# A change to a kernel

A Trainium2 kernel in Tile. Each change is traced through the code before it is run; then its result is given, and at the end why.

## The inputs

From the reference program:

~~~python
D_MODEL = 1024
BATCH = 1
SEQ = 512
DEPTH = 2
N_A_LAYERS = DEPTH // 2
N_B_LAYERS = DEPTH - N_A_LAYERS
LRU_WIDTH = D_MODEL
LRU_BLOCKS = 8
LRU_BLOCK_W = LRU_WIDTH // LRU_BLOCKS
CONV_WIDTH = 4
LRU_C = 8.0
HEAD_DIM = 128
Q_HEADS = D_MODEL // HEAD_DIM
KV_HEADS = 2
Q_PER_KV = Q_HEADS // KV_HEADS
DILATION_GROUPS = ((128, 1), (512, 4), (2048, 16))
N_GROUPS = len(DILATION_GROUPS)
ATT_BLOCK = 128
ROPE_DIM = HEAD_DIM // 4
ROPE_THETA = 500000.0
FFN_HIDDEN = -(-8 * D_MODEL // (3 * 256)) * 256
EPS = 1e-6
NEG_INF = -1e30
kernel_name = "yoco_rglru_dilated_swa_hybrid"
_drawn_inputs = setup_inputs
def setup_inputs(seed: int = 0) -> dict:
    key = jax.random.key(seed)
    ks = jax.random.split(key, 32)
    def nrm(k, shape, fan_in):
        return jax.random.normal(k, shape, jnp.float32) * (fan_in ** -0.5)
    def gain(k, shape):
        return 1.0 + 0.05 * jax.random.normal(k, shape, jnp.float32)
    def bias(k, shape):
        return 0.01 * jax.random.normal(k, shape, jnp.float32)
    nA, nB = N_A_LAYERS, N_B_LAYERS
    a8 = jax.random.uniform(ks[9], (nA, LRU_WIDTH), jnp.float32, 0.9, 0.999)
    a0 = a8 ** (1.0 / LRU_C)
    lam = jnp.log(a0) - jnp.log1p(-a0)
    return {
        "x": jax.random.normal(ks[0], (BATCH, SEQ, D_MODEL), jnp.float32),
        "positions": jnp.broadcast_to(jnp.arange(SEQ, dtype=jnp.int32)[None, :], (BATCH, SEQ)),
        "a_norm": gain(ks[1], (nA, D_MODEL)),
        "a_w_in": nrm(ks[2], (nA, D_MODEL, 2 * LRU_WIDTH), D_MODEL),
        "a_conv_w": nrm(ks[3], (nA, CONV_WIDTH, LRU_WIDTH), CONV_WIDTH),
        "a_conv_b": bias(ks[4], (nA, LRU_WIDTH)),
        "a_gate_a_w": nrm(ks[5], (nA, LRU_BLOCKS, LRU_BLOCK_W, LRU_BLOCK_W), LRU_BLOCK_W),
        "a_gate_a_b": bias(ks[6], (nA, LRU_WIDTH)),
        "a_gate_x_w": nrm(ks[7], (nA, LRU_BLOCKS, LRU_BLOCK_W, LRU_BLOCK_W), LRU_BLOCK_W),
        "a_gate_x_b": bias(ks[8], (nA, LRU_WIDTH)),
        "a_lambda": lam,
        "a_w_out": nrm(ks[10], (nA, LRU_WIDTH, D_MODEL), LRU_WIDTH),
        "a_ffn_norm": gain(ks[11], (nA, D_MODEL)),
        "a_ffn_w_in": nrm(ks[12], (nA, D_MODEL, 2 * FFN_HIDDEN), D_MODEL),
        "a_ffn_w_out": nrm(ks[13], (nA, FFN_HIDDEN, D_MODEL), FFN_HIDDEN),
        "kv_norm": gain(ks[14], (D_MODEL,)),
        "w_kv": nrm(ks[15], (D_MODEL, N_GROUPS * 2 * KV_HEADS * HEAD_DIM), D_MODEL),
        "k_norm": gain(ks[16], (N_GROUPS, HEAD_DIM)),
        "b_norm": gain(ks[17], (nB, D_MODEL)),
        "b_w_q": nrm(ks[18], (nB, D_MODEL, N_GROUPS * Q_HEADS * HEAD_DIM), D_MODEL),
        "b_q_norm": gain(ks[19], (nB, N_GROUPS, HEAD_DIM)),
        "b_w_o": nrm(ks[20], (nB, Q_HEADS * HEAD_DIM, D_MODEL), Q_HEADS * HEAD_DIM),
        "b_ffn_norm": gain(ks[21], (nB, D_MODEL)),
        "b_ffn_w_in": nrm(ks[22], (nB, D_MODEL, 2 * FFN_HIDDEN), D_MODEL),
        "b_ffn_w_out": nrm(ks[23], (nB, FFN_HIDDEN, D_MODEL), FFN_HIDDEN),
    }
def setup_inputs(seed=0):
    import zlib
    import numpy as np
    out = dict(_drawn_inputs(seed))
    spreads = {}
    factors = {'a_gate_a_b': 8.0,
     'a_gate_x_b': 8.0,
     'kv_norm': 6.101,
     'k_norm': 8.0,
     'b_norm': 8.0,
     'b_q_norm': 8.0,
     'b_ffn_norm': 7.789}
    for name, (base, spread) in spreads.items():
        noise = np.random.default_rng([zlib.crc32(name.encode()), seed]).standard_normal(out[name].shape)
        drawn = base * np.exp(spread * noise) if base else spread * noise
        out[name] = __import__('jax').numpy.asarray(drawn.astype(out[name].dtype))
    for name, factor in factors.items():
        out[name] = (out[name] * factor).astype(out[name].dtype)
    return out
~~~

## The kernel

This version passes the check below. Parts that the changes do not touch are left out, as marked.

~~~python
import itertools
import math
import numpy as np
import concourse.bass as bass
from concourse import mybir
F32 = mybir.dt.float32
F32R = mybir.dt.float32r
BF16 = mybir.dt.bfloat16
I32 = mybir.dt.int32
AF = mybir.ActivationFunctionType
ALU = mybir.AluOpType
PSUM = bass.MemoryType.PSUM
D = 1024
T = 512
KB = 8
HID = 2816
HB = HID // 128
EPS = 1e-6
NEG = 1e30
MAGIC = 12582912.0
INV_FREQ = [1.0, 0.44036659598350525, 0.1939227432012558, 0.08539710193872452,
            0.03760603070259094, 0.016560440883040428, 0.007292664609849453,
# ... lines 23 to 25 left out
MIDDLE = "S1.T1 GA.B11 GB.B21 L S2.T2 O O S3.T3 O S4.B22 O UB.T4"
ORDERS = ["GA.B11 GB.B21 O S1.T1 S2.T2 O S3.T3 S4.B22 UB.T4", MIDDLE, MIDDLE, MIDDLE,
          "S1.T1 GA.B11 GB.B21 L S2.T2 O S3.T3 S4.B22 UB.T4 O O L O"]
C_AN, C_AF, C_KV, C_BN, C_BF, C_CB, C_GA, C_GX, C_LAM, C_CW = [8 * i for i in range(10)]
N_PAR = C_CW + 32
def _three(v):
    a = round(v * 512.0) / 512.0
    b = round((v - a) * 2097152.0) / 2097152.0
    return a, b, v - a - b
def behind(tc, inst, f):
    tc.add_manual_dep(inst.ins, f.ins.name, mybir.DependencyInfo(
        mybir.DependencyClass.NoSync, mybir.DependencyReason.DATA), reason="order")
class Pool:
    def __init__(self, pool):
        self.pool = pool
    def tile(self, shape, dtype, **k):
        n = shape[-1]
        step = 64 // (2 if dtype == BF16 else 4)
        if math.prod(shape[1:]) % step:
            n = -(-n // step) * step
        return self.pool.tile([*shape[:-1], n], dtype, **k)[..., :shape[-1]]
class Stream:
    def __init__(self, tc, nc, pool, pieces, ahead_load, ahead_split):
        self.tc, self.nc, self.pool, self.pieces = tc, nc, pool, pieces
        self.al, self.asp = ahead_load, ahead_split
        self.raw, self.parts = {}, {}
        self.nl = self.ns = self.cut = 0
        self.hold, self.gate = {}, {}
    def _load(self, i):
# ... lines 55 to 57 left out
        r = self.pool.tile([128, 1024], F32, name=f"wr{i}", tag="wr", bufs=2)
        if len(ap.shape) == 3:
            self.raw[i] = (r, ap.shape[1] * ap.shape[2])
            def load():
                a = self.nc.sync.dma_start(r.rearrange("q (b c) -> q b c", b=ap.shape[1]), ap)
                if i in self.gate:
                    behind(self.tc, a, self.gate[i])
# ... lines 65 to 69 left out
    def _cuts(self, i, w):
        return [slice(0, 256), slice(256, 512), slice(512, 1024)] if i < self.cut else [slice(0, w)]
    def _split(self, i):
        nc = self.nc
        hi = self.pool.tile([128, 1024], F32R, name=f"wh{i}", tag="wh")
        lo = self.pool.tile([128, 1024], F32R, name=f"wl{i}", tag="wl")
# ... lines 76 to 79 left out
        def do(c):
            with self.tc.high_priority():
                nc.scalar.copy(hi[:, c], r[:, c])
                kind = self.pieces[i][1]
                if kind == "dma":
                    nc.scalar.mul(lo[:, c], r[:, c], -1.0)
                    nc.gpsimd.dma_start(lo[:, c], self.pieces[i][0][:, c], accum_op=ALU.add)
                else:
                    eng = nc.gpsimd if kind == "pool" else nc.vector
                    a = eng.tensor_tensor(lo[:, c], r[:, c], hi[:, c].bitcast(F32), ALU.subtract)
                    if i in self.hold:
                        behind(self.tc, a, self.hold[i])
        return [lambda c=c: do(c) for c in self._cuts(i, w)]
    def start(self, n, *queues):
        self.cut = self.nl = self.ns = n
        self.queues = queues
        loads, splits = zip(*[(self._load(i), self._split(i)) for i in range(n)])
        return [[x[j] for x in y] for y in (loads, splits) for j in range(3)]
    def load_to(self, i):
        while self.nl < min(len(self.pieces), i + 1):
            for step in self._load(self.nl):
                step()
            self.nl += 1
    def prefetch(self, i):
        n = len(self.pieces)
        self.load_to(i + self.al)
        while self.ns < min(n, i + self.asp + 1):
            for step in self._split(self.ns):
                step()
            self.ns += 1
    def get(self, i):
        self.prefetch(i)
        return self.parts.pop(i)
def trunk(tc, A, out):
    nc = tc.nc
    V, S, G, PE = nc.vector, nc.scalar, nc.gpsimd, nc.tensor
    def mm3(ps, w, x, first, last, on=False):
        (wh, wl), (xh, xl) = w, x
        PE.matmul(ps, wh, xh, start=first, stop=False, skip_group_check=on)
        PE.matmul(ps, wh, xl, start=False, stop=False, skip_group_check=on)
        PE.matmul(ps, wl, xh, start=False, stop=last, skip_group_check=on)
    pieces = []
    def add_pieces(aps, kind="", but=0):
        start = len(pieces)
        pieces.extend((a, "" if but and i % but == 0 else kind) for i, a in enumerate(aps))
        return start
    lru_order = [8, 9, 10, 11, 12, 13, 14, 15, 0, 1, 2, 3, 4, 5, 6, 7]
# ... lines 127 to 130 left out
    class Ffn:
        def __init__(self, wi, wo, gain):
            self.gain = gain
            self.wi, self.wo = A[wi], A[wo]
            self.split = None
            self.steps = []
            for j in range(2):
                self.steps += [("plain", j, b, add_pieces([self.wi[b]])) for b in (j, HB + j)]
            for q, names in enumerate(ORDERS):
                waiting = list(range(0, 8, 2 if q else 4))
                for name in names.split():
                    if name == "O":
# ... lines 143 to 145 left out
                        else:
                            w = self.wo[m:m + 4, :, :256]
                        self.steps.append(("out", q, m, add_pieces([w.rearrange("b q c -> q b c")])))
                    elif name == "L":
                        self.steps.append(("parts",))
                    else:
                        first = len(pieces)
                        for kk in range(2):
                            pieces.append((None, lambda hi, lo, *a: self.split(*a, hi, lo), q, name, kk))
                        self.steps.append(("product", q, name, first))
            self.last = [add_pieces([self.wo[m][:, 128 * (HB - 4):128 * HB]]) for m in range(8)]
        def part(self, u, q, k, i):
            b = (HB if u else 0) + 2 + 4 * q + 2 * i
            return self.wi[b:b + 2, :, 512 * k:512 * k + 512].rearrange("b q c -> q b c")
# ... lines 160 to 164 left out
    with tc.tile_pool(name="keep", bufs=1) as kp, tc.tile_pool(name="wts", bufs=3) as wp, \
            tc.tile_pool(name="ps", bufs=1, space=PSUM) as pp:
        kp, wp = Pool(kp), Pool(wp)
        ws = Stream(tc, nc, wp, pieces, 2, 1)
        rotation = itertools.cycle(["mm", "mm", "mm", "X"])
        def bank(tag=None, name="ps"):
            tag = tag or next(rotation)
            return pp.tile([128, 512], F32, name=name, tag=tag, bufs={"mm": 3, "PT": 2}.get(tag, 1))
        h = [kp.tile([128, T], F32, name=f"h{k}") for k in range(KB)]
        xhs, xls = (kp.tile([128, KB * T], F32R, name=n).rearrange("q (k t) -> q k t", k=KB) for n in ("xh", "xl"))
        xh, xl = ([x[:, k] for k in range(KB)] for x in (xhs, xls))
        par = kp.tile([128, 128], F32, name="par")[:, :N_PAR]
        ident = kp.tile([128, 128], F32, name="ident")
        ones = kp.tile([128, 128], F32, name="ones")
        ones_r = kp.tile([128, 128], F32R, name="ones_r")
        ssum = kp.tile([128, T], F32, name="ssum")
        def run(steps):
            for step in steps:
                step()
        G.memset(ones, 1.0)
        load_a, load_b, load_c, *splits = ws.start(2, nc.scalar)
        nc.sync.dma_start(par, A["par"])
        run(load_a)
# ... lines 188 to 194 left out
        def rsqrt(v, pool, tag):
            w = v.shape[-1]
            y = pool.tile([128, w], F32, name=tag + "y", tag=tag + "y")
            a = pool.tile([128, w], F32, name=tag + "a", tag=tag + "a")
# ... lines 199 to 208 left out
        def split(src, gain, hi, lo):
            a = S.activation(hi, src, AF.Copy, scale=gain)
            V.scalar_tensor_tensor(lo, src, gain, hi.bitcast(F32), ALU.mult, ALU.subtract)
            return a
        def halve(src, hi, lo, eng=None):
            S.copy(hi, src)
            (eng or V).tensor_tensor(lo, src, hi.bitcast(F32), ALU.subtract)
        def squares(k, pool, tag="sq", bufs=1):
            if k == 0:
                S.activation(ssum, h[0], AF.Square)
            else:
                sq = pool.tile([128, T], F32, name="sq", tag=tag, bufs=bufs)
                S.activation(sq, h[k], AF.Square)
                return V.tensor_add(ssum, ssum, sq)
        def gain(c, k):
            return par[:, c + k:c + k + 1]
        def mean_squares(pool, views, tag):
            ps = bank("O")
            for j, v in enumerate(views):
                PE.matmul(ps[:, j:j + 1], v, ones[:, 0:1], start=True, stop=True)
            v = pool.tile([128, len(views)], F32, name=tag + "v", tag=tag + "v")
            V.tensor_scalar(v, ps[:, :len(views)], 1.0 / D, EPS, ALU.mult, ALU.add)
            return v, rsqrt(v, pool, tag)
        def norm_factors(pool):
            return mean_squares(pool, [ssum[:, 128 * n:128 * n + 128] for n in range(4)], "nr")[1]
        def diagonals(dh, dl, r):
            for n in range(4):
                c = slice(128 * n, 128 * n + 128)
                V.tensor_scalar(dh[:, c], ident, r[:, n:n + 1], None, ALU.mult)
                a = V.scalar_tensor_tensor(dl[:, c], ident, r[:, n:n + 1], dh[:, c].bitcast(F32),
                                           ALU.mult, ALU.subtract)
            return a
        def spread(dh, dl, rb, copy):
            ps = bank("O")
            PE.matmul(ps, ones_r, dh, start=True, stop=False)
            PE.matmul(ps, ones_r, dl, start=False, stop=True)
            copy(rb, ps)
            return rb
        def norm_rows(pool, r, hold):
            dh, dl = (pool.tile([128, T], F32R, name=n, tag="q", bufs=3) for n in ("dgh", "dgl"))
            ws.hold[hold] = diagonals(dh, dl, r)
            return spread(dh, dl, pool.tile([128, T], F32, name="rb", bufs=1), V.tensor_copy)
        def out_proj(p0, nk, per, act_h, act_l, after):
            i = p0
            for m in range(8):
                ps = bank()
                parts = []
                for k in range(nk):
                    if k % per == 0:
                        parts = ws.get(i)
                        i += 1
                    c = (k % per) * 128
                    mm3(ps, (parts[0][:, c:c + 128], parts[1][:, c:c + 128]), (act_h[k], act_l[k]), k == 0, k == nk - 1)
                after(m, ps)
        with tc.tile_pool(name="lru", bufs=2) as lp, \
                tc.tile_pool(name="few", bufs=2) as ls:
            lp = Pool(lp)
            small = Pool(ls)
            warm = lp.tile([128, T], F32, name="warm", tag="y", bufs=4).bitcast(BF16)[:, :T]
# ... lines 268 to 271 left out
            with tc.high_priority():
                lam = par[:, C_LAM:C_LAM + 8]
                sp4, nsp8 = (small.tile([128, 8], F32, name=n, bufs=1) for n in ("sp4", "nsp8"))
                l1 = small.tile([128, 8], F32, name="l1", bufs=1)
                l2 = small.tile([128, 8], F32, name="l2", bufs=1)
                l3 = small.tile([128, 8], F32, name="l3", bufs=1)
# ... lines 278 to 300 left out
            def in_block(i, tag=None, between=None, at=5):
                ps = bank(tag)
                wh, wl = ws.get(i)
                for k in range(KB):
                    c = slice(128 * k, 128 * k + 128)
                    mm3(ps, (wh[:, c], wl[:, c]), (xh[k], xl[k]), k == 0, k == KB - 1)
                    if k == at and between:
                        between()
                return ps
            parts = [ws.get(0), ws.get(1)]
            first = [bank(), bank()]
            for k in range(KB):
# ... lines 313 to 315 left out
            with tc.high_priority():
                for k in range(KB):
                    ws.hold[3] = squares(k, lp, "q", 3)
            norm = []
            def soon(fn, *args):
                with tc.high_priority():
                    norm.append(fn(*args))
# ... lines 323 to 326 left out
            gwh, gwl = ([lp.tile([128, 1024], F32R, name=f"{n}{i}", bufs=1) for i in range(2)] for n in ("gwh", "gwl"))
            for g in range(2):
                raw = lp.tile([128, 1024], F32, name="gwr", tag="rate", bufs=4)
                nc.sync.dma_start(raw, A["gates"][g])
                S.copy(gwh[g], raw)
                behind(tc, V.tensor_tensor(gwl[g], raw, gwh[g].bitcast(F32), ALU.subtract), ws.hold[4])
            def perm(t):
                return t.rearrange("q (n i p) -> q n p i", n=4, i=32, p=4)
            def mine(t):
                return t.rearrange("q (n p i) -> q n p i", n=4, p=4, i=32)
            hgh = [lp.tile([128, T], F32R, name=f"hgh{k}", bufs=1) for k in range(KB)]
            hgl = [None] * KB
            gated = [lp.tile([128, T], F32, name=f"gated{k}", bufs=1) for k in range(KB)]
            rate, tau, runs, done = [None] * 4, [None] * 4, [], []
            def act_order(inst):
                for f in runs:
                    behind(tc, inst, f)
            def end_run():
                runs[:], done[:] = done, []
            def x_block(b, ps):
                xp = lp.tile([128, 640], F32, name="xp", bufs=2)[:, :T + 4]
                G.memset(xp[:, 0:3], 0.0)
                V.tensor_tensor(perm(xp[:, 3:3 + T]), mine(ps), mine(rb), ALU.mult)
                xc = lp.tile([128, T], F32, name="xc", bufs=5)
# ... lines 351 to 358 left out
            def x_parts(b, xc):
                parts = [lp.tile([128, T], F32R, name=n) for n in ("xch", "xcl")]
                with tc.high_priority():
                    halve(xc, *parts)
                return b, xc, parts
            def x_gates(b, xc, parts):
                c = slice(128 * b, 128 * b + 128)
                pr, pi = bank("SO"[b % 2]), bank("PT")
                for g, ps in enumerate((pr, pi)):
                    mm3(ps, (gwh[g][:, c], gwl[g][:, c]), parts, True, True)
                sl = slice(T * (b % 2), T * (b % 2) + T)
                if b % 2 == 0:
                    rate[b // 2] = lp.tile([128, 2 * T], F32, name="rate", bufs=4)
                    tau[b // 2] = lp.tile([128, 2 * T], F32, name="tau", bufs=4)
                r = rate[b // 2][:, sl]
                act_order(S.activation(r, pr, AF.Sigmoid, bias=gain(C_GA, b)))
                ig = lp.tile([128, T], F32, name="ig")
                act_order(S.activation(ig, pi, AF.Sigmoid, bias=gain(C_GX, b)))
                done.append(S.activation(tau[b // 2][:, sl], r, AF.Tanh, scale=sp4[:, b:b + 1]))
                V.tensor_tensor(gated[b], ig, xc, ALU.mult)
            def decays(half):
                end_run()
                for b in range(4 * half, 4 * half + 4):
                    a = rate[b // 2][:, T * (b % 2):T * (b % 2) + T]
                    done.append(S.activation(a, a, AF.Exp, scale=nsp8[:, b:b + 1]))
                    act_order(done[-1])
                end_run()
                for t in tau[2 * half:2 * half + 2]:
                    done.append(S.activation(t, t, AF.Sqrt))
                    act_order(done[-1])
                end_run()
            def recur(b):
                a, t = (x[b // 2][:, T * (b % 2):T * (b % 2) + T] for x in (rate, tau))
                V.scalar_tensor_tensor(gated[b], a, 1.0, gated[b], ALU.add, ALU.mult)
                V.tensor_tensor(gated[b], gated[b], t, ALU.mult)
                V.tensor_tensor_scan(gated[b], a, gated[b], 0.0, ALU.mult, ALU.add)
            def y_block(b, ps):
                y = lp.tile([128, T], F32, name="y", bufs=4)
                V.tensor_tensor(y, ps, rb, ALU.mult)
                return b, y
            def y_gate(b, y):
                z = lp.tile([128, T], F32, name="z", tag="xc", bufs=5)
                act_order(S.activation(perm(z), mine(y), AF.Gelu_apprx_tanh))
                V.tensor_tensor(z, z, gated[b], ALU.mult)
                hgl[b] = lp.tile([128, T], F32R, name="hgl", tag=f"gated{b}", bufs=1)
                halve(z, hgh[b], hgl[b])
            xs, ys, decayed, ready = [], [], [], 0
            ws.asp = 2
            for i, m in enumerate(lru_order):
                ps = first.pop(0) if first else in_block(p_in + i)
                if i in (5, 6, 8, 9):
                    for _ in range(2):
                        b = xs[0][0]
                        x_gates(*xs.pop(0))
                    if b % 4 == 3:
                        decays(b // 4)
                        decayed += range(b - 3, b + 1)
                        ready += 1
                if m < 8:
                    ys.append(y_block(m, ps))
                else:
                    xs.append(x_block(m - 8, ps))
                if i in (3, 5, 6, 8):
                    xs[:2] = [x_parts(*x) for x in xs[:2]]
                if i not in (6, 9):
                    for b in decayed[:2]:
                        recur(decayed.pop(0))
                while ys and ready == 2 and ys[0][0] < 8 - len(decayed):
                    y_gate(*ys.pop(0))
            ws.asp = 1
            def end_a(m, ps):
                V.tensor_tensor(mine(h[m]), mine(h[m]), perm(ps), ALU.add)
                split(h[m], gain(C_AF, m), xh[m], xl[m])
                squares(m, lp, "q", 3)
            for ms in ((0, 1), *((m,) for m in range(2, 8))):
                parts = [ws.get(p_aout + m) for m in ms]
                first = [bank() for m in ms]
                for k in range(KB):
                    c = slice(128 * k, 128 * k + 128)
                    for ps, (wh, wl) in zip(first, parts):
                        mm3(ps, (wh[:, c], wl[:, c]), (hgh[k], hgl[k]), k == 0, k == KB - 1)
                for m, ps in zip(ms, first):
                    end_a(m, ps)
        def by_time(t):
            return t.rearrange("q (t a i) -> q a t i", t=4, a=4)
        def in_turn(t):
            return t.rearrange("q (a t i) -> q a t i", t=4, a=4)
        class Temps:
            def __init__(self, pool):
                self.pool = pool
            def tile(self, shape, dtype, name, **k):
                t = self.pool.tile([128, 2 * T], dtype, name=name, tag="e", bufs=N_TMP)
                return t[:, :shape[1]] if len(shape) == 2 else t.rearrange("q (i t) -> q i t", i=2)
        def swiglu(fp, p, after, meanwhile=iter(())):
            ws.asp, ws.al = 2, 4
            temps = Temps(fp)
            def chunk():
                return [fp.tile([128, 4, T], F32R, name=n, bufs=1) for n in ("gh", "gl")]
            homes = {n: [x[:, 4 * k:4 * k + 4, 256 * t:256 * t + 256] for x in (xhs, xls)]
                     for n, k, t in (("B11", 0, 0), ("B21", 1, 0), ("B22", 1, 1), ("T4", 0, 1))}
            sums = [fp.tile([128, 4, T], F32R, name=f"T{i}", bufs=1) for i in range(1, 4)]
            for i, x in enumerate(sums):
                homes[f"T{i + 1}"] = [x[:, 2 * w:2 * w + 2].rearrange("q a (b t) -> q (a b) t", b=2) for w in range(2)]
            chunks = {}
            def pair_tile(name="e"):
                return temps.tile([128, 2, T], F32, name=name)
            def turn_tile():
                return fp.tile([128, 16, 4, 32], F32, name="wt", bufs=1)
            def quarters(x):
                return x.rearrange("q a (b t) -> q (a b) t", b=2)
            d = turn_tile().rearrange("q a b i -> q (a b i)").rearrange("q (w k t) -> q w k t", w=2, k=4)
            d0, d1 = (d[:, i] for i in range(2))
            x22, t = (quarters(pair_tile(n)) for n in ("x22", "t"))
            late = slice(256, 512)
            def differences(k, dst):
                for i in range(4):
                    x = h[4 * k + i]
                    V.tensor_tensor(dst[:, i], x[:, 0:256], x[:, late], ALU.subtract)
            def gained(dst, src, k):
                for i in range(4):
                    S.activation(dst[:, i], src(i), AF.Copy, scale=gain(p.gain, 4 * k + i))
            def combine(dst, src, x, op):
                for i in range(4):
                    V.scalar_tensor_tensor(dst[:, i], src(i), gain(p.gain, i), x[:, i], ALU.mult, op)
            def make_t1():
                differences(0, d0)
                for i in range(4):
                    split(d0[:, i], gain(p.gain, i), *(x[:, i] for x in homes["T1"]))
            def make_t23():
                gained(x22, lambda i: h[4 + i][:, late], 1)
                combine(t, lambda i: d0[:, i], x22, ALU.add)
                S.activation(homes["T2"][0], t, AF.Copy, scale=-1.0)
                combine(x22, lambda i: h[i][:, late], x22, ALU.subtract)
                S.activation(homes["T3"][0], x22, AF.Copy, scale=-1.0)
            def low_t23():
                for n, src in (("T2", t), ("T3", x22)):
                    hi, lo = homes[n]
                    V.scalar_tensor_tensor(lo, src, -1.0, hi.bitcast(F32), ALU.mult, ALU.subtract)
            def make_t4():
                differences(1, d1)
                gained(d1, lambda i: d1[:, i], 1)
                combine(d0, lambda i: d0[:, i], d1, ALU.subtract)
            raws = {}
            def fetch(q, n):
                if q == len(ORDERS):
                    return
                r = raws[q, n] = fp.tile([128, 4, 512], F32, name=n, bufs=1)
                u, k = {"GA": (0, 0), "GB": (0, 1), "S1": (1, 0), "S3": (0, 0), "UB": (1, 1)}[n]
                for i in range(2):
                    c = r[:, 2 * i:2 * i + 2]
                    nc.sync.dma_start(c, p.part(u, q, k, i))
                    if n in ("S1", "S3"):
                        nc.gpsimd.dma_start(c, p.part(1, q, n == "S1", i), accum_op=ALU.add)
            def split_weights(q, name, kk, hi, lo):
                n = name[:2]
                home = {"S2": "S1", "S4": "GB"}.get(n, n)
                def half(n):
                    return raws[q, n][:, :, 256 * kk:256 * kk + 256]
                def add(n, other):
                    V.tensor_tensor(half(n), half(n), half(other), ALU.add)
                r = half(home).rearrange("q b (k c) -> q k b c", k=2)
                hi, lo = (x.rearrange("q (k b c) -> q k b c", k=2, b=4) for x in (hi, lo))
                S.copy(hi, r)
                V.tensor_tensor(lo, r, hi.bitcast(F32), ALU.subtract)
                second, fourth = ("GA", "GB") if q else ("S1", "S2")
                if n == second:
                    add("S1", "GA")
                if n == fourth:
                    add("GB", "S1")
                if kk:
                    for x in {second: ["GA"], fourth: ["S1"], "S4": ["GB"], "S3": ["S3"], "UB": ["UB"]}.get(n, []):
                        fetch(q + 1, x)
            p.split = split_weights
            rows, plain, acc = [], {}, {}
            def plain_block(j, b, i):
                ps = bank("mm" if plain else "X")
                wh, wl = ws.get(i)
                for k in range(KB):
                    c = slice(128 * k, 128 * k + 128)
                    mm3(ps, (wh[:, c], wl[:, c]), (xh[k], xl[k]), k == 0, k == KB - 1)
                plain[b] = ps
                if b == 0:
                    make_t1()
                    p.r = norm_factors(fp)
                    rows.extend(temps.tile([128, T], F32R, name=n) for n in ("dgh", "dgl"))
                    diagonals(*rows, p.r)
                elif b == HB:
                    rows[:] = [spread(*rows, fp.tile([128, 768], F32, name="rb", bufs=1)[:, :T], S.copy)]
            def plain_pair(j):
                if j == 0:
                    plain["g"], plain["w"] = pair_tile("g"), pair_tile("w")
                g, w = (plain[n][:, j] for n in "gw")
                V.tensor_tensor(g, plain[j], rows[0], ALU.mult)
                S.activation(g, g, AF.Silu)
                V.scalar_tensor_tensor(w, plain[HB + j], -1.0, rows[0], ALU.mult, ALU.mult)
                V.tensor_tensor(w, w, g, ALU.mult)
                if j:
                    chunks[0] = chunk()
                    halve(plain["w"], *(x[:, 2:4] for x in chunks[0]))
            def gate(half, ps, part):
                for i in range(2):
                    V.tensor_tensor(part[:, i], ps[i], part[:, i], ALU.add)
                    S.activation(part[:, i], part[:, i], AF.Silu, scale=p.r[:, 2 * half + i:2 * half + i + 1])
            turned = {}
            def results(q, half, up, part):
                if q not in turned:
                    turned[q] = turn_tile()
                for i in range(2):
                    j = 2 * half + i
                    V.scalar_tensor_tensor(part[:, i], up[i], p.r[:, j:j + 1], part[:, i], ALU.mult, ALU.mult)
                for i in range(2):
                    j = 2 * half + i
                    V.transpose(turned[q][:, :, j], part[:, i].rearrange("q (b i) -> q b i", i=32))
            def land(q):
                if q + 1 < len(ORDERS):
                    hi, lo = chunks[q + 1] = chunk()
                else:
                    hi, lo = chunks[q + 1] = sums[:2]
                src = turned.pop(q).rearrange("q (m b) t i -> q m b (t i)", b=4)
                for a in range(4):
                    for b in range(4):
                        (nc.gpsimd if a == 0 else nc.sync).dma_start(
                            lo[32 * b:32 * b + 32, :, 128 * a:128 * a + 128].bitcast(F32), src[32 * a:32 * a + 32, :, b])
            def parts_of():
                hi, lo = chunks[max(chunks)]
                for m in range(4):
                    S.copy(hi[:, m], lo[:, m].bitcast(F32))
                    V.tensor_tensor(lo[:, m], lo[:, m].bitcast(F32), hi[:, m].bitcast(F32), ALU.subtract)
            def product(q, name, first):
                n, x = name.split(".")
                begins = n in ("GA", "GB", "S1")
                if begins:
                    acc[n, q] = [bank(t) for t in {"GA": ("PT", "PT"), "GB": ("X", "mm"), "S1": ("O", "S")}[n]]
                ps = acc[{"S2": "GA", "S3": "GA", "UB": "GA", "S4": "S1"}.get(n, n), q]
                xc, xd = homes[x]
                for kk in range(2):
                    wh, wl = (t.rearrange("q (k c) -> q k c", k=2) for t in ws.get(first + kk))
                    for k in range(2):
                        for i in range(2):
                            c = slice(128 * i, 128 * i + 128)
                            mm3(ps[i], *[(x[:, 2 * kk + k, c], y[:, 2 * kk + k, c]) for x, y in [(xc, xd)]],
                                (wh[:, k], wl[:, k]), begins and kk == k == 0, kk == k == 1, not begins)
                if n in ("GA", "S2", "S1"):
                    part = acc["after " + n, q] = pair_tile()
                    for i in range(2):
                        S.copy(part[:, i], ps[i])
                elif n == "S3":
                    part = acc["after S3", q] = acc["after S1", q]
                    for i in range(2):
                        V.tensor_tensor(part[:, i], ps[i], part[:, i], ALU.add)
                elif n == "GB":
                    gate(0, ps, acc["after GA", q])
                elif n == "S4":
                    gate(1, ps, acc["after S2", q])
                    results(q, 1, [acc["after S3", q][:, i] for i in range(2)], acc["after S2", q])
                elif n == "UB":
                    results(q, 0, ps, acc["after GA", q])
                    land(q)
            def out_block(c, m, i):
                nb = 2 if c else 4
                wh, wl = (t.rearrange("q (b k m) -> q b k m", b=nb, m=128) for t in ws.get(i))
                nk = 8 // nb
                src = [x if c else x[:, 2:4] for x in chunks[c]]
                for b in range(nb):
                    ps = bank("X" if b == 2 else "mm")
                    for k in range(nk):
                        mm3(ps, (wh[:, b, k], wl[:, b, k]), [x[:, k] for x in src], k == 0, k == nk - 1)
                    x = h[m + b]
                    if c:
                        V.tensor_tensor(by_time(x), by_time(x), in_turn(ps), ALU.subtract)
                    else:
                        V.tensor_tensor(x, x, ps, ALU.subtract)
            early = {1: make_t23, 2: lambda: (low_t23(), plain_pair(0)), 3: lambda: plain_pair(1),
                     8: lambda: (make_t4(), halve(d0, *homes["T4"]))}
            E = mybir.EngineType
            with tc.manual_schedule(engines={E.PE, E.DVE, E.Activation, E.SP, E.Pool}):
                ws.load_to(2)
                fetch(0, "GA")
                ws.load_to(3)
                for n in ("GB", "S1", "S3", "UB"):
                    fetch(0, n)
                for s, (kind, *what) in enumerate(p.steps):
                    {"plain": plain_block, "product": product, "out": out_block, "parts": parts_of}[kind](*what)
                    early.get(s, lambda: None)()
                    if s > 12:
                        next(meanwhile, None)
                for _ in meanwhile:
                    pass
            with tc.manual_schedule(engines={mybir.EngineType.PE}):
                for ms in ((0, 1), *((m,) for m in range(2, 8))):
                    parts = [ws.get(p.last[m]) for m in ms]
                    banks = [bank("mm") for m in ms]
                    for ps, (wh, wl) in zip(banks, parts):
                        for k in range(4):
                            c = slice(128 * k, 128 * k + 128)
                            mm3(ps, (wh[:, c], wl[:, c]), [x[:, k] for x in chunks[len(ORDERS)]], k == 0, k == 3)
                    for m, ps in zip(ms, banks):
                        after(m, ps)
            ws.asp, ws.al = 1, 2
        with tc.tile_pool(name="tables", bufs=1) as rp:
            rp = Pool(rp)
            with tc.tile_pool(name="ffn1", bufs=2) as fp:
                fp = Pool(fp)
                tables = []
                def make_tables():
                    tables.extend((yield from rotary(nc, A, rp, fp)))
                def after_f1(m, ps):
                    V.tensor_tensor(by_time(h[m]), by_time(h[m]), in_turn(ps), ALU.subtract)
                    split(h[m], gain(C_KV, m), xh[m], xl[m])
                    squares(m, Temps(fp))
                swiglu(fp, p_f1, after_f1, make_tables())
            with tc.tile_pool(name="att", bufs=2) as ap:
                ap = Pool(ap)
                attention(tc, A, ap, ws, dict(locals()))
        with tc.tile_pool(name="ffn2", bufs=2) as fp:
            fp = Pool(fp)
            def after_f2(m, ps):
                halves = [(slice(0, 2), nc.scalar), (slice(2, 4), nc.sync)]
                for c, queue in halves if m == 7 else [(slice(0, 4), nc.sync)]:
                    x = by_time(h[m])[:, :, c]
                    V.tensor_tensor(x, x, in_turn(ps)[:, :, c], ALU.subtract)
                    c = slice(128 * c.start, 128 * c.stop)
                    queue.dma_start(out[m][:, c], h[m][:, c])
            swiglu(fp, p_f2, after_f2)
N_TMP = 6
N_KN = 4
STATS = 5
N_PR = 4
LAG = 3
START_Q = 10
def rotary(nc, A, rp, tp):
    V, S = nc.vector, nc.scalar
    rp.tile([128, 16], F32, name="pad")
    far = rp.tile([128, 4, 160], BF16, name="far", bufs=1)
    S.dma_start(far, A["far"])
    grow = rp.tile([128, 6, 128], F32, name="grow", bufs=1)
    S.dma_start(grow, A["row_gains"])
    pos = rp.tile([128, 8], I32, name="pos", bufs=1)
    S.dma_start(pos, A["pos"])
    inv = rp.tile([128, 16], F32, name="inv", bufs=1)
    S.dma_start(inv, A["inv_freq"])
    posf = rp.tile([128, 8], F32, name="posf", bufs=1)
    cc = rp.tile([128, 8, 16], F32, name="cc", bufs=1)
    ss = rp.tile([128, 8, 2, 16], F32, name="ss", bufs=1)
    tmp = tp.tile([128, 768], F32, name="rtmp", tag="rb", bufs=1)
    ang, a1, a0, s1, k2, t = (tmp[:, 128 * i:128 * i + 128] for i in range(6))
    yield
    yield
    yield
    V.tensor_scalar(grow[:, 3:6], grow[:, 3:6], -(128.0 ** -0.5), None, ALU.mult)
    V.tensor_copy(posf, pos)
    V.tensor_tensor(ang.rearrange("q (c f) -> q c f", f=16), posf.unsqueeze(2).to_broadcast([128, 8, 16]),
                    inv.unsqueeze(1).to_broadcast([128, 8, 16]), ALU.mult)
    two_pi = 2.0 * math.pi
    def rounded(dst, src, f):
        V.tensor_scalar(dst, src, f, MAGIC, ALU.mult, ALU.add)
        V.tensor_scalar(dst, dst, -MAGIC, None, ALU.add)
    def fma(dst, x, c, y):
        V.scalar_tensor_tensor(dst, x, c, y, ALU.mult, ALU.add)
    m0 = _three(math.remainder(2.0 ** 14, two_pi))
    m1 = _three(math.remainder(2.0 ** 23, two_pi))
    c3 = _three(two_pi)
    rounded(a0, ang, 2.0 ** -14)
    fma(s1, a0, -(2.0 ** 14), ang)
    yield
    rounded(a1, a0, 2.0 ** -9)
    fma(a0, a1, -512.0, a0)
    yield
    fma(s1, a0, m0[0], s1)
    fma(s1, a1, m1[0], s1)
    yield
    rounded(k2, s1, 1.0 / two_pi)
    fma(s1, k2, -c3[0], s1)
# ... lines 732 to 760 left out
def attention(tc, A, ap, ws, env):
    nc = tc.nc
    V, S, G, PE = nc.vector, nc.scalar, nc.gpsimd, nc.tensor
# ... lines 764 to 767 left out
    ap.tile([128, 112], F32, name="pad", bufs=1)
    def by_phase(t):
        return t.rearrange("q (n p i) -> q p n i", n=4, p=4)
    def phases(t):
        return t.rearrange("q (p n i) -> q p n i", n=4, p=4)
    sph = ap.tile([128, T], F32, name="sph", tag="kn", bufs=N_KN)
    G.tensor_copy(phases(sph), by_phase(ssum))
    views = [t[:, 128 * j:128 * j + 128] for t in (ssum, sph) for j in range(4)]
    epsv = ap.tile([128, 8], F32, name="epsv", bufs=1)
    rstd = []
    def stats():
        msq, r = env["mean_squares"](ap, views, "ms")
        rstd.append(r)
        V.tensor_scalar(epsv, msq, EPS, None, ALU.mult)
        S.dma_start(near, A["near"])
    near = ssum.bitcast(BF16).rearrange("q (p k) -> q p k", p=4)
    def collect(raw, nh, j, n, st, tab, g_row):
        if j == 0:
            st["sq"] = ap.tile([128, n * nh], F32, name="sqc", tag=f"sqc{nh}").rearrange("q (t i) -> q t i", i=nh)
            st["kn"] = []
        dst = ap.tile([128, 512], F32, name="kn", tag="kn", bufs=N_KN)
# ... lines 789 to 796 left out
    def rotate(x, nh, tab):
        a = ap.tile([128, 4, 32], F32, name="ra", tag="ra")[:, :nh]
        b = ap.tile([128, 4, 32], F32, name="rbt", tag="rbt", bufs=1)[:, :nh]
        cct = cc[:, tab].unsqueeze(1).unsqueeze(1).to_broadcast([128, nh, 2, 16])
        sst = [ss[:, tab, c, :].unsqueeze(1).to_broadcast([128, nh, 16]) for c in range(2)]
        V.tensor_tensor(*(v.rearrange("q h (c f) -> q h c f", c=2) for v in (a, x[:, :, 0:32])), cct, ALU.mult)
        V.tensor_tensor(b[:, :, 0:16], x[:, :, 16:32], sst[0], ALU.mult)
        V.tensor_tensor(b[:, :, 16:32], x[:, :, 0:16], sst[1], ALU.mult)
        V.tensor_tensor(x[:, :, 0:32], a, b, ALU.add)
    def normed(st, nh, tab, turn, lag, tiles=range(4)):
        kn = dict(zip(tiles, st["kn"]))
        first, n = tiles[0], len(tiles)
        def factors():
            sq = st["sq"]
            V.scalar_tensor_tensor(sq, sq, 1.0 / 128.0,
                                   epsv[:, tab + first:tab + first + n].unsqueeze(2).to_broadcast([128, n, nh]),
                                   ALU.mult, ALU.add)
            st["r"] = rsqrt(sq.rearrange("q t i -> q (t i)"), ap, f"qr{nh}")
        def scale(t):
            j = nh * (t - first)
            x = kn[t].rearrange("q (h d) -> q h d", d=128)[:, :nh]
            V.tensor_tensor(x, x, st["r"][:, j:j + nh].unsqueeze(2).to_broadcast([128, nh, 128]), ALU.mult)
# ... lines 819 to 822 left out
    later, now = [], [0]
    def at(steps, fn):
        later.append((now[0] + steps, len(later), fn))
        later.sort(key=lambda e: e[:2])
    def tick():
        now[0] += 1
        while later and later[0][0] <= now[0]:
            later.pop(0)[2]()
    free = itertools.chain(["mm", "mm", "mm", "X", "S", "O"] * 4, ["mm", "mm", "mm", "X"] * 2, itertools.repeat("mm"))
    def project(p0, xh, xl, done, tiles=range(4)):
        ps = [None] * 4
        for kk in range(4):
            wh, wl = ws.get(p0 + kk)
            for t in tiles:
                r = slice(128 * t, 128 * t + 128)
# ... lines 838 to 849 left out
    kh, kl = ([[ap.tile([128, 512], F32R, name=f"{n}{g}{a}", bufs=1) for g in range(3)] for a in range(2)]
              for n in ("kh", "kl"))
    vh, vl = ([ap.tile([128, 3, 512], F32R, name=f"{n}{a}", bufs=1) for a in range(2)] for n in ("vh", "vl"))
    v2h, v2l = (ap.tile([128, 2, 512], F32R, name=n, tag=n, bufs=1) for n in ("ph", "pl"))
    xph, xpl = [], []
    for k in range(KB):
        tags = (("qt", 12), ("qt", 12)) if k < 6 else (("qh", 3), ("ql", 3))
        for lst, src, (tag, bufs), eng in ((xph, xh, tags[0], S.copy), (xpl, xl, tags[1], G.tensor_copy)):
            lst.append(ap.tile([128, T], F32R, name="xp", tag=tag, bufs=bufs))
            eng(phases(lst[k]), by_phase(src[k].bitcast(F32)))
    at(STATS, stats)
    ws.asp = 2
    for g in range(3):
        def done_kv(t, ps, g=g, st={}):
# ... lines 864 to 875 left out
            for v, r, hi, lo in parts:
                S.activation(hi, v, AF.Copy, scale=r)
                V.scalar_tensor_tensor(lo, v, r, hi.bitcast(F32), ALU.mult, ALU.subtract)
            if g == 2 and t % 2 == 1:
                def shift(i=t // 2):
                    cs = slice(256 * i, 256 * i + 256)
                    for src, dst in ((v2h, vh), (v2l, vl)):
                        for b, r, w in ((1, lo_half, hi_half), (2, hi_half, lo_half)):
                            for a in range(2):
                                nc.gpsimd.dma_start(dst[a][w, b, cs].bitcast(F32).rearrange("q (p d) -> q p d", p=2),
                                              src[r, i].bitcast(F32).rearrange("q (p a d) -> q a p d", p=2, a=2)[:, a])
                at(2, shift)
            if t == 3:
                def turn(j, rows):
                    c = slice(128 * j, 128 * j + 128)
                    pt = bank("PT")
                    for i in range(2):
                        PE.transpose(pt[:, 128 * i:128 * i + 128], rows[:, 128 * i:128 * i + 128], ident)
                    for a in range(2):
                        halve(pt[:, 128 * a:128 * a + 128], kh[a][g][:, c], kl[a][g][:, c])
# ... lines 896 to 901 left out
    def project_q(kv):
        early, late, every = range(2), range(2, 4), range(4)
        passes = [(0, every), (1, every), (2, early), (2, late)] if kv else [(g, every) for g in range(3)]
        for j, (g, tiles) in enumerate(passes):
            def done_q(t, ps, g=g, st={}, tiles=tiles, j=j):
                collect(ps, 4, t - tiles[0], len(tiles), st, t, 3 + g)
                if t == tiles[-1]:
                    def turn(j, rows):
                        pt = bank("X" if kv and g else "PT")
                        for i in range(4):
                            PE.transpose(pt[:, 128 * i:128 * i + 128], rows[:, 128 * i:128 * i + 128], ident)
                        q = ap.tile([128, 4, 4, 32], F32, name="qt", bufs=12)
                        S.copy(q, pt.rearrange("q (h p i) -> q p h i", h=4, p=4))
                        qt[j, kv, g] = q
                        if not kv and not j:
                            query_part(0, 0, g)
                    normed(st, 4, 0, turn, {3: 7}.get(j, 8), tiles)
            yield from project(p_q + 12 * kv + 4 * j, xh, xl, done_q, tiles)
    def first(fn):
        def run(*args):
            with tc.high_priority():
                return fn(*args)
        return run
    o_t = ap.tile([128, 4, 384], F32, name="o_t", bufs=1)
    qs_, prs, phs, pos_, filling = {}, {}, {}, {}, [True]
    def query_part(kv, n, g):
        if kv and n % 2:
            tags = (f"kh{g}0", f"kl{g}0", 1)
        else:
            tags = ("qh", "ql", 3)
        qh, ql = [ap.tile([128, 512], F32R, name=x, tag=x, bufs=tags[2]) for x in tags[:2]]
        halve(qt.pop((n, kv, g)).rearrange("q p h i -> q (p h i)"), qh, ql)
        qs_[kv, n, g] = qh, ql
    def query_parts(kv, n):
        for g in range(3):
            if (kv, n, g) not in qs_:
                query_part(kv, n, g)
    def scores(kv, n, p):
# ... lines 940 to 957 left out
        pr = ap.tile([128, 512], F32, name="pr", tag="pr", bufs=N_PR)
        mn = ap.tile([128, 2], F32, name="mn", bufs=4)
        softmax(n, p, ps, pr, mn, g0, w, nb)
        prs[kv, n, p] = pr
        if n < 3 and p == (2 if kv else 3) or not kv and p == 3 and (0, 1, 2) in qt:
            query_parts(kv + n // 3, (n + 1) % 4)
    @first
    def softmax(n, p, ps, pr, mn, g0, w, nb):
# ... lines 966 to 973 left out
        den = ap.tile([128, 1], F32, name="den", bufs=4)
# ... lines 975 to 977 left out
    def blocks(n, p):
        nb = 1 if n == 0 else 2
        return [(0, n - nb + 1 + j) for j in range(nb)] + [(g, p) for g in ((1,) if n < 2 else (1, 2))]
    def turned(kv, n, p):
        pr = prs.pop((kv, n, p))
        pt = bank("PT")
        nb = len(blocks(n, p))
        for j in range(nb):
            c = slice(128 * j, 128 * j + 128)
            PE.transpose(pt[:, c], pr[:, c], ident)
        if p % 2 == 0:
            tags = ("vh0", "vl0") if kv and p else ("ph", "pl")
            phs[kv, n, p // 2] = [ap.tile([128, 4, 2, 128], F32R, name=x, tag=x, bufs=1) for x in tags]
        ph, pl = phs[kv, n, p // 2]
        first(halve)(pt.rearrange("q (b k) -> q b k", k=128)[:, :nb], ph[:, :nb, p % 2], pl[:, :nb, p % 2])
    def values(kv, n, p):
# ... lines 994 to 1000 left out
        for j, (g, vt) in enumerate(bl):
            for i in range(1 if g == 0 else 2):
# ... lines 1003 to 1007 left out
                mm3(po[:, c0:c0 + cw], (vh[kv][:, g, vs], vl[kv][:, g, vs]), x, j == 0,
                    j == len(bl) - 1 and i == 1)
        if p < 3:
            return
        src = po.rearrange("q (p h i) -> q h p i", p=4, h=4)
        ns = slice(128 * n, 128 * n + 128)
        if kv == 0 and n < 3:
            S.copy(o_t[:, :, ns].rearrange("q h (p i) -> q h p i", p=4), src)
        else:
            halve(src, *(x[:, 4 * kv:4 * kv + 4, ns].rearrange("q h (p i) -> q h p i", p=4)
                         for x in (env["xhs"], env["xls"])))
    def attend():
        units = [(kv, n, p) for kv in range(2) for n in range(4) for p in range(4)]
        for u in range(32 + LAG):
            if u >= LAG:
                turned(*units[u - LAG])
            yield u + 0.4
            if u < 32:
                scores(*units[u])
            yield u + 1.0
            if u >= LAG and (u - LAG) % 2:
                values(*units[u - LAG])
    def out_half(kv, after):
        for m in range(8):
            if m % 2 == 0:
                wh, wl = ws.get(p_o + 4 * kv + m // 2)
            ps = bank("mm" if kv == 0 else None)
            for k in range(4):
# ... lines 1036 to 1043 left out
    def drain(*its):
        for it in its:
            for _ in it:
                pass
    def move():
        for i in range(4):
            halve(o_t[:, i, :], xh[i][:, 0:384], xl[i][:, 0:384])
# ... lines 1051 to 1053 left out
    plan = [(q1, 38 - START_Q, 0, 12.5), (q1, 6, 12.5, 16), (q1, 4, 16, 18.5), (o0, 16, 19.8, 36.4)]
    given = [0] * len(plan)
    for k, u in enumerate(attend()):
        for i, (fill, steps, u0, u1) in enumerate(plan):
            if u <= u0:
                continue
            due = steps if u >= u1 else int(steps * (u - u0) / (u1 - u0))
            while given[i] < due:
                next(fill, None)
                given[i] += 1
                if i == 1 and given[i] == steps:
                    move()
                if i == 2 and given[i] == steps:
                    filling[0] = False
        if k % 2:
            tick()
    drain(o0)
    ws.asp = 1
    for _ in out_half(1, lambda m: env["squares"](m, ap, "qh", 3)):
        pass
# ... lines 1074 to 1077 left out
    def blocks(w):
        k, n = w.shape
        return w.reshape(k // 128, 128, n // 128, 128).transpose(2, 1, 0, 3).reshape(n // 128, 128, k)
    def cols(v):
        return v.reshape(8, 128).T
# ... lines 1083 to 1107 left out
def _masks():
    import ml_dtypes
    i = np.arange(32)[:, None]
    off = (4 * np.arange(32)[None, :] + np.arange(4)[:, None]).reshape(1, 128)
    n, j = np.repeat(np.arange(4), 32)[None], np.tile(np.arange(32), 4)[None]
    near = np.stack([np.concatenate([off >= 4 * i + p, off <= 4 * i + p], axis=1) for p in range(4)], axis=1)
    causal = (n < 3) | (j <= i)
    far = np.stack([causal, causal & ((i - j) % 4 == 0)], axis=1)
    none = np.zeros((32, 2, 96), bool)
    far = np.concatenate([far, none[:, :, :32], far[:, ::-1, 64:], none], axis=2).reshape(32, 2, 2, 160)
    far = far.transpose(0, 2, 1, 3).reshape(32, 4, 160)
    return [np.tile(np.where(ok, 0.0, NEG).astype(ml_dtypes.bfloat16), (4, 1, 1)) for ok in (near, far)]
def kernel(**inputs):
# ... lines 1121 to 1125 left out
    args = {k: nc.dram_tensor(f"in_{k}", v.shape, mybir.dt.from_np(v.dtype), kind="ExternalInput").ap()
            for k, v in arrays.items()}
    out = nc.dram_tensor("out_h", (8, 128, 512), F32, kind="ExternalOutput").ap()
# ... lines 1129 to 1134 left out
~~~

## The check

Each version is built for the chip and then run in the instruction-level simulator with its race detector on. The run must end, and the outputs must be finite and agree with the reference within bounds. A version can fail by a data race, a semaphore race, a deadlock, NaN or inf, wrong values, a read of memory that it has not written, or a refusal by the build. The simulator fills memory that was never written with NaN and refuses most reads of bytes that still belong to an earlier tile. Tile gives a tile its slot at its first write; tiles of one tag take their slots in the order in which the code first writes them, while other ready work may be reordered; a deadlock over slots is found when the kernel is built.

## Change 1, to the kernel above

~~~diff
--- before.py
+++ after.py
@@ -450,7 +450,7 @@
                 t = self.pool.tile([128, 2 * T], dtype, name=name, tag="e", bufs=N_TMP)
                 return t[:, :shape[1]] if len(shape) == 2 else t.rearrange("q (i t) -> q i t", i=2)
         def swiglu(fp, p, after, meanwhile=iter(())):
-            ws.asp, ws.al = 2, 4
+            ws.asp, ws.al = 2, 9
             temps = Temps(fp)
             def chunk():
                 return [fp.tile([128, 4, T], F32R, name=n, bufs=1) for n in ("gh", "gl")]
@@ -632,12 +632,14 @@
                      8: lambda: (make_t4(), halve(d0, *homes["T4"]))}
             E = mybir.EngineType
             with tc.manual_schedule(engines={E.PE, E.DVE, E.Activation, E.SP, E.Pool}):
-                ws.load_to(2)
+                ws.load_to(p.steps[2][3])
                 fetch(0, "GA")
-                ws.load_to(3)
+                ws.load_to(p.steps[3][3])
                 for n in ("GB", "S1", "S3", "UB"):
                     fetch(0, n)
                 for s, (kind, *what) in enumerate(p.steps):
+                    if kind == "product" and what[0] == len(ORDERS) - 1:
+                        ws.al = 4
                     {"plain": plain_block, "product": product, "out": out_block, "parts": parts_of}[kind](*what)
                     early.get(s, lambda: None)()
                     if s > 12:
~~~

### Trace

1. The hunks.
   - Hunk 1: `ws.asp, ws.al = 2, 9`. The load lookahead becomes 9 pieces. It touches tag "wr" (2 slots) and the order of the SP queue.
   - Hunk 2a: `ws.load_to(p.steps[2][3])` and `ws.load_to(p.steps[3][3])` replace the constants 2 and 3. They touch the same tag and queue, around `fetch(0, ...)`.
   - Hunk 2b: `ws.al = 4` from the first product of q = 4.

2. Indices. A plain step is `("plain", j, b, add_pieces(...))`, so `[3]` is a piece number. With s the first FFN piece, steps 2 and 3 give s+2 and s+3. A product is `("product", q, name, first)`, so `what[0]` is q. For ("parts",) `what` is empty, but the test on `kind` stops first. No index fails.

3. Piece numbers relative to s.
   - Plain: 0-3.
   - q=0: GA 4,5; GB 6,7; O 8; S1 9,10; S2 11,12; O 13; S3 14,15; S4 16,17; UB 18,19.
   - q=1: S1 20,21; GA 22,23; GB 24,25; S2 26,27; O 28,29; S3 30,31; O 32; S4 33,34; O 35; UB 36,37.
   - q=2 and q=3 repeat this, 18 and 36 later.
   - q=4: S1 74 to S2 81; O 82; then UB 87,88; O 89-91.

   Product pieces carry `None` as source. The head of `_load` is left out, but `fetch` loads their data, so they are taken not to use "wr".

4. Entry. If the pieces are contiguous, the previous get with al=2, asp=1 has loaded 0 and 1 and split 0. Load 2 takes the slot of 0, already split. Load 3 needs the slot of 1, whose split is written later, in `get(0)`. Does SP stall for ever? The split of 1 runs on ACT and DVE and needs raw 1 and an old wh/wl slot that PE frees; neither needs a later SP transfer. The old constants 2 and 3 lay below `nl`, yet the old `get(0)` also wrote load 3 before the split of 1, so this form is not new. It closes.

5. First trips. SP order is 2, GA, 3, GB, S1, S3, UB, 8.
   - Load 8 is written in `get(0)` and waits for the split of 2, written in that same prefetch.
   - GA is read by split 4 at `get(2)`, and GB by split 6 at `get(4)`; both fetches precede load 8.
   - Load 13 comes at `get(4)` and takes the slot of 3, split at `get(1)`.

6. Middle trip, the serious question: three O loads with only two slots. Load 28 is at `get(19)`, 29 at `get(20)`, 32 at `get(23)`. Load 32 waits for the split of 28, written at `get(26)`. SP stands from 23 to 26. What stands behind it? `split_weights` for piece 25, also in `get(23)` but after its `load_to`, calls `fetch(2, "S1")`. Is that needed before split 28? Splits 26 and 27 read `raws[1, "S1"]`, an older tile; the new S1 is first read by split 38 at `get(36)`. The Pool accumulate of that fetch waits too, but split 28 uses DVE, since O pieces have kind "".

7. The "L" step between GB and S2 reads what `land(0)` writes. `land(0)` follows `get(19)`, so its SP transfers stand after load 28 and before load 29, ahead of the stall. Its slot, `chunk()` with bufs=1, waits for readers of chunks[0], O 8 and O 13, which are past. So `parts_of` is not behind load 32.

8. Split 28 further needs a wh/wl slot of three, freed by PE finishing piece 25. GB reads `raws[1, "GB"]`, fetched in q=0. No cycle.
   - Load 35 at `get(26)` waits for split 29 at `get(27)`, needing PE to finish piece 26. That uses T2, no later SP transfer.
   - fetch S3 (`get(29)`), GB (`get(32)`) and UB (`get(35)`) follow and are read in q=2.

9. Later trips. Load 46 at `get(37)` takes the slot of 32, split at `get(30)`; `land(1)` follows it unobstructed. Load 47 takes 35's slot. Load 50 at `get(41)` waits for split 46 at `get(44)`; `land(1)` and fetch(3, GA) of `get(39)` precede it. q=3 is the same with 64, 65, 68, 71.

10. Last trip. `get(73)` loads 82, then `land(3)` follows, then al becomes 4. `get(74)` asks for 78, already passed. Load 89 comes at `get(85)`, 90 at `get(86)`, 91 at `get(87)` beside split 89, 92 at `get(88)` beside split 90, as al=4 always ordered them; `land(4)` follows. The tail loop and `ws.asp, ws.al = 1, 2` are untouched. The second `swiglu` resets al to 9 and uses its own `p`.

11. Data. Raw tiles are keyed by piece number, "wr" tiles are first written in piece order, and a load into a reused slot waits for the previous tile's readers under Tile's tracking. The Trainium skill's DMA page says two DMAs on one queue are not ordered by the queue; here ordering rests on those tracked waits. Weights come from inputs never written, so an earlier load reads the same values. No shape, bank or space changes.

12. Forecast. No fault is found. The riskiest new access is load 32 at `get(23)`, parked on SP before split 28. It closes because `land(0)` and all q=1 fetches precede it, and the `fetch(q + 1, x)` behind it feeds only q=2. The unseen `_load` lines leave a small doubt, and deadlock is the alternative. The version is expected to pass.

Verdict before the run: it passes the check (chance of passing: 86 in 100).

### Result

The version passed the check. It also gave the right result on a Trainium2 chip.

## Why change 1 passed

A near version deadlocked:

~~~text
DeadlockException: Deadlock detected!
Tile wr119_3618 (needed by I-3619, InstDMACopy from kernel.py::68) is waiting for a slot of tag 'wr' of pool 'wts' (bufs=2); all of that tag's slots are held by wr117_3580, wr118_3600.
If the tiles on a line above must be live at the same time, raise bufs= for their tag or give some of them another tag.
  line 1129, in kernel: with _tile.TileContext(nc) as tc:
~~~

From that version to this one:

~~~diff
--- before.py
+++ after.py
@@ -639,4 +639,6 @@
                     fetch(0, n)
                 for s, (kind, *what) in enumerate(p.steps):
+                    if kind == "product" and what[0] == len(ORDERS) - 1:
+                        ws.al = 4
                     {"plain": plain_block, "product": product, "out": out_block, "parts": parts_of}[kind](*what)
                     early.get(s, lambda: None)()
~~~

The place most likely to break is the end of q = 4. The order there is `UB.T4 O O L O`, and `land(4)` queues most of its transfers on SP. The following "L" (`parts_of`) reads them on ACT and DVE. Any load queued on SP before `land(4)` must therefore wait only on splits written before "L".

`ws.al = 4` keeps this true. Counting from the first FFN piece, load 92 comes at `get(88)` and reuses the slot of 90, which is split in that same prefetch. Load 93 comes after `land(4)`.

The near version keeps 9 there. Load 95 is written at `get(86)`, ahead of `land(4)`, and needs the slot of 93. That piece is split only in `get(91)`, after "L". The cycle is: load 95 waits for split 93, which follows `parts_of`, which waits for `land(4)`, which sits on SP behind load 95.

The message fits: `wr119` waits while `wr117` and `wr118` hold both slots. These are likely 95, 93 and 94, taking 24 earlier pieces; that base is in left-out lines.

In the middle groups `land` is queued before the stalled load. The rule comes from the code: `manual_schedule` fixes the SP, ACT and DVE order, and "wr" has two slots.

The trace in hindsight. Step 10 decided it: its load numbers for q = 4 and "`land(4)` follows" are the order that the near version breaks. Its reason, "as al=4 always ordered them", leans on the old setting and never shows what 9 would do: load 95 ahead of `land(4)`, with split 93 behind the "L" step. Steps 6 to 9 tested the same loop in the middle groups, and their counts hold on recount. Step 12 names load 32 as the riskiest access; the near version's message points at the tail instead. Steps 3 and 12 rested on left-out `_load` lines; the pass settles that doubt for the build and the simulator, and the chip run gave the right result.

To carry over. When a prefetch distance grows under a fixed queue order, check for each load queued ahead of a result transfer whether the split that frees its slot is written before or after the step that reads that transfer, above all in the last group, where the order differs.
